# Hybrid layer: gated linear recurrence, pooling mixer, mixture of experts, gated embedding

A Trainium2 kernel in raw Bass, and a series of changes to it. Each change is traced through the code, then its result is given.

The kernel gives each engine its own instruction stream, and explicit semaphores order the streams. The sync queue loads 512-column weight pieces into six ring slots in the order of `FRONT`, and each load counts 16 on that slot's `landed` semaphore, except the first half of the first piece, which counts 16 on `first_landed`. The tensor engine writes eight PSUM banks; a use of a bank in the front part is counted on `filled` when its product ends and on `emptied` when the scalar or vector engine has read it. In the front part the two recurrence gates share one packed weight buffer, `gate_a`, and each gate bank carries half of each gate, which the scalar engine sorts into `r_` and `i_` before the vector engine scans. After that come the output projection, a loop over expert pairs repeated for as many passes as the routing needs, and the gated embedding.

## The inputs

The reference program's inputs, by name, type and shape:

~~~text
x_prompt: float32 [1, 256, 1024]
x_sample: float32 [8, 4, 1024]
p_prompt: float32 [1, 1, 256, 256]
p_sample: float32 [1, 8, 4, 256]
state_lru_h: float32 [1, 8, 1024]
state_conv: float32 [1, 8, 3, 1024]
state_pool: float32 [1, 8, 15, 1024]
g_mix: float32 [1, 1024]
w_in: float32 [1, 1024, 4096]
conv_w: float32 [1, 4, 1024]
conv_b: float32 [1, 1024]
w_rg_a: float32 [1, 16, 64, 64]
b_rg_a: float32 [1, 1024]
w_rg_x: float32 [1, 16, 64, 64]
b_rg_x: float32 [1, 1024]
lru_lambda: float32 [1, 1024]
pool_w: float32 [1, 4, 256, 256]
pool_scale: float32 [1, 1024]
w_proj_a: float32 [1, 1024, 1024]
w_proj_b: float32 [1, 1024, 1024]
w_out: float32 [1, 1024, 1024]
g_moe: float32 [1, 1024]
w_router: float32 [1, 1024, 32]
b_router: float32 [1, 32]
w_gate_up: float32 [1, 32, 1024, 2048]
b_gate_up: float32 [1, 32, 2048]
w_down: float32 [1, 32, 1024, 1024]
b_down: float32 [1, 32, 1024]
g_ple: float32 [1, 1024]
w_ple_gate: float32 [1, 1024, 1024]
w_ple: float32 [1, 256, 1024]
g_ple_post: float32 [1, 1024]
g_final: float32 [1024]
~~~

## The kernel

This version passes the check below. Parts that the changes do not touch are left out, as marked.

~~~python
from contextlib import ExitStack
import concourse.bass as bass
from concourse import mybir
ALU = mybir.AluOpType
ACT = mybir.ActivationFunctionType
AX = mybir.AxisListType
F32 = mybir.dt.float32
BF16 = mybir.dt.bfloat16
I32 = mybir.dt.int32
U32 = mybir.dt.uint32
P = 128
D = 1024
KC = D // P
SEQ = 256
DB, DS = 8, 4
NTOK = SEQ + DB * DS
TT = 3
ROWS = [128, 128, 32]
TAIL = 48
CONV = 4
PB = 15
PG = 4
WIN = [2, 4, 8, 16]
HIST = DB * (PB + 1 + CONV - 1)
PLE = 256
EPS = 1e-6
NE = 32
TOPK = 4
CAP = 64
PASSES = -(-NTOK // CAP)
NCH = NE * PASSES
LIMIT, ALPHA = 7.0, 1.702
XA_W = (CONV - 1) + SEQ + DB * (CONV - 1 + DS)
XC_W = XA_W - (CONV - 1)
XB_W = PB + SEQ + DB * (PB + DS)
SLOTS = 6
FRONT = [("in", 0, 0), ("in", 2, 1), ("in", 1, 2), ("in", 3, 3), ("in", 4, 4), ("in", 5, 5),
         ("in", 6, 0), ("in", 7, 1), ("b", 0, 2), ("b", 1, 3), ("a", 0, 4), ("a", 1, 5),
         ("out", 0, 0), ("out", 1, 1)]
MOE_SLOT = [2, 3, 4, 5, 0, 1]
CHUNK_BANK = {"gate": 0, "hT": 0, "xT": 1, "up": 1, "x": 2, "out": 2}
B_S, B_Y = 3, [4, 5, 6]
PAIRS = NE // 2
GATE_LOADS, SMALL_LOADS = 4, 3
GU_PIECES, PIECES = KC // 2, KC // 2 + 2
BIAS_PARTS = 3
BIAS_ROWS = BIAS_PARTS * NE
V_GMIX, V_CW, V_CB, V_BRA, V_BRX, V_LAM, V_PS, V_GMOE, V_GPLE = 0, 8, 40, 48, 56, 64, 72, 80, 88
NVEC = 96
def front_pieces():
    uses, turn = [0] * SLOTS, {}
    for w, j, s in FRONT:
        turn[(w, j)] = (s, uses[s])
        uses[s] += 1
    return turn
def z_order():
    out = []
    for p in range(4):
        out += [2 * p, 2 * p + 1, 8 + 2 * p, 9 + 2 * p]
    return out + list(range(16, 32))
# ... lines 61 to 63 left out
    def take(name, bank=None):
        if bank is None:
            bank = ring[at[0] % 4]
            at[0] += 1
        turns[name] = (bank, uses[bank])
        uses[bank] += 1
# ... lines 70 to 112 left out
def plan_tail():
    names = []
    for kind in ("x2T", "pg"):
        names += [(kind, t, h) for t in range(TT) for h in range(2)]
    return {name: (n % 8, n // 8) for n, name in enumerate(names)}
def chunk_turn(kind, n):
    turn = {"gate": 0, "hT": 1, "xT": 0, "up": 1, "x": -1, "out": 2}[kind]
    return CHUNK_BANK[kind], (max(0, 2 * n + turn) if isinstance(n, int) else n * 2 + turn)
def last_product(w, j):
    if w == "in":
        return ("z", [c for c in z_order() if c // 4 == j][-1])
    return ("out", j, TT - 1) if w == "out" else (w, 4 * j + 3)
def hybrid_layer(nc, x_prompt, x_sample, p_prompt, p_sample, state_lru_h, state_conv, state_pool,
# ... lines 126 to 132 left out
    with ctx:
        def sb(name, shape, dt=F32):
            return ctx.enter_context(nc.sbuf_tensor(name, shape, dt))
        def sem(name):
            return ctx.enter_context(nc.semaphore(name))
        ps = ctx.enter_context(nc.psum_tensor("ps", [P, 8, 512], F32))
# ... lines 139 to 226 left out
        square_tail = ring[:, MOE_SLOT[5], 0:2, :].rearrange("p a b -> p (a b)")
        landed = [sem(f"ring_landed{s}") for s in range(SLOTS)]
        filled = [sem(f"psum_filled{b}") for b in range(8)]
        emptied = [sem(f"psum_emptied{b}") for b in range(8)]
        x_landed = [sem(f"x_landed{t}") for t in range(TT)]
        piece_landed = [sem(f"piece_landed{q}") for q in range(PIECES)]
        piece_used_up = [sem(f"piece_used_up{q}") for q in range(PIECES)]
        vec_landed = [sem(f"vec_landed{i}") for i in range(2)]
        hist_landed = sem("hist_landed")
        gates_landed = sem("gates_landed")
        small_landed = sem("small_landed")
        consts_set = sem("consts_set")
        lam_abs = sem("lam_abs")
        lam_exp = sem("lam_exp")
        ones_set = sem("ones_set")
        diag_ready = sem("diag_ready")
        first_landed = sem("first_half_landed")
        xc_ready = sem("xc_ready")
        decay_ready = sem("decay_ready")
        decay_gated = sem("decay_gated")
        square_ready = sem("square_ready")
        mult_ready = sem("mult_ready")
        h_scanned = sem("h_scanned")
        ya_ready = sem("ya_ready")
        mixed_ready = sem("mixed_ready")
        merged_ready = sem("merged_ready")
        x_back = sem("x_back")
        state_stored = sem("state_stored")
        top_ready = sem("top_ready")
        member_ready = sem("member_ready")
        passes_ready = sem("passes_ready")
        sel_ready = sem("sel_ready")
# ... lines 259 to 290 left out
        def tok(t):
            return slice(t * P, t * P + ROWS[t])
        def prompt_samples(buf, pad):
            return buf[:, pad:pad + SEQ], \
                buf[:, pad + SEQ:pad + SEQ + DB * (pad + DS)].rearrange("p (b w) -> p b w", b=DB)
        def quarter(q):
            rows = ring[:, MOE_SLOT[q // 2], :, :].rearrange("p a b -> p (a b)").rearrange("p (k c) -> p k c", k=4)
            return rows[:, 2 * (q % 2):2 * (q % 2) + 2, :]
        def whole_piece(q):
            return ring[:, MOE_SLOT[q], :, :].rearrange("p a b -> p (a b)")
        def column_half(name):
            t, half = (name[2], name[1]) if name[0] == "out" else (name[1], name[2])
            at = ROWS[t] * half if t == TT - 1 else 0
            return slice(at, at + ROWS[t])
        def wait_filled(eng, name):
            bank, turn = turns[name]
            eng.wait_ge(filled[bank], turn + 1)
            return bank
        def wait_read(eng, name):
            bank, turn = turns[name]
            eng.wait_ge(emptied[bank], turn + 1)
        def begin_chunk(eng, kind, n):
            bank, turn = chunk_turn(kind, n)
            eng.wait_ge(emptied[bank], turn + bank_uses[bank])
            return bank
        def chunk_filled(eng, kind, n):
            bank, turn = chunk_turn(kind, n)
            eng.wait_ge(filled[bank], turn + (bank_uses[bank] + 1))
            return bank
        def chunk_read(eng, kind, n):
            bank, turn = chunk_turn(kind, n)
            eng.wait_ge(emptied[bank], turn + (bank_uses[bank] + 1))
        def pair_bank(i):
            return B_Y[i % 3], i // 3
        tail_turns = plan_tail()
        def wait_tail_filled(eng, name):
            bank, turn = tail_turns[name]
            eng.wait_ge(t_filled[bank], turn + 1)
            return bank
        def wait_tail_read(eng, name):
            bank, turn = tail_turns[name]
            eng.wait_ge(t_emptied[bank], turn + 1)
        class Chain:
            def __init__(self, eng, s):
                self.eng, self.s, self.n = eng, s, 0
            def __call__(self, ins):
                ins.then_inc(self.s, 1)
                self.n += 1
                return self.n
            def need(self, n):
                self.eng.wait_ge(self.s, n)
            def link(self, ins):
                self.need(self(ins))
        FRONT_IN = {"in": w_in[0], "a": w_proj_a[0], "b": w_proj_b[0], "out": w_out[0]}
# ... lines 345 to 347 left out
        def load_vectors(eng, part):
            for at, v in shares[part]:
                rows = v.rearrange("a (c p) -> (a c) p", p=P) if v is not conv_w \
                    else v.rearrange("a k (c p) -> (a k c) p", p=P)
                eng.dma_start(raw_vec[at:at + rows.shape[0], :], rows).then_inc(vec_landed[part], 16)
        block = ctx.enter_context(nc.Block())
        @block.sync
        def _(sp):
            def piece(dst_slot, src):
                return sp.dma_start(ring[:, dst_slot, :, :], src.rearrange("(k p) c -> p k c", p=P))
            def front_piece_used(w, j):
                bank, turn = turns[last_product(w, j)]
                sp.wait_ge(filled[bank], turn + 1)
            for t in range(2):
                sp.dma_start(x_tok[:, t, :], x_prompt[0, P * t:P * t + P, :]).then_inc(x_landed[t], 16)
            sp.dma_start(x_tok[0:32, 2, :], x_sample.rearrange("b t d -> (b t) d")).then_inc(x_landed[2], 16)
            def half_piece(k0):
                rows = FRONT_IN["in"][P * k0:P * k0 + 4 * P, 0:512].rearrange("(k p) c -> p k c", p=P)
                return sp.dma_start(ring[:, FRONT[0][2], k0:k0 + 4, :], rows)
            half_piece(0).then_inc(first_landed, 16)
            half_piece(4).then_inc(landed[FRONT[0][2]], 16)
            holder = {FRONT[0][2]: FRONT[0][:2]}
            for kind, w in enumerate((w_rg_a, w_rg_x)):
                heads = w[0].rearrange("(c q) i j -> q i c j", q=2)
                for q in range(2):
                    at = 64 * (q ^ kind)
                    sp.dma_start(gate_a[64 * q:64 * q + 64, :, at:at + 64], heads[q]).then_inc(gates_landed, 16)
            for w, j, s in FRONT[1:]:
                if (w, j) == ("in", 1):
                    sp.wait_ge(hist_landed, 16 * 3)
                    sp.dma_start(poolw[:], pool_w[0].rearrange("g (k p) c -> p g k c", p=P)).then_inc(small_landed, 16)
                    sp.dma_start(wrouter[:], w_router[0].rearrange("(k p) e -> p k e", p=P)).then_inc(small_landed, 16)
                    sp.dma_start(brouter[:], b_router[0:1, :].partition_broadcast(P)).then_inc(small_landed, 16)
                if s in holder:
                    front_piece_used(*holder[s])
                piece(s, FRONT_IN[w][:, 512 * j:512 * j + 512]).then_inc(landed[s], 16)
                holder[s] = (w, j)
            gu_rows = w_gate_up[0].rearrange("e k c -> (e k) c")
            dn_rows = w_down[0].rearrange("e k c -> (e k) c")
            def piece_used(q, n):
                if q == GU_PIECES - 1 or q == PIECES - 1:
                    chunk_filled(sp, "up" if q < GU_PIECES else "out", n - 1)
                else:
                    sp.wait_ge(piece_used_up[q], n)
            def expert_piece(q, e):
                if q < GU_PIECES:
                    src = gu_rows[bass.ds(e * D + 2 * P * q, 2 * P), :].rearrange("(p k) c -> p (k c)", k=2)
                else:
                    src = dn_rows[bass.ds(e * D + 4 * P * (q - GU_PIECES), 4 * P), :] \
                        .rearrange("(p k) c -> p (k c)", k=4)
                sp.dma_start(whole_piece(q), src).then_inc(piece_landed[q], 16)
            for q in range(PIECES):
                front_piece_used(*holder[MOE_SLOT[q]])
                expert_piece(q, 0)
            with sp.Fori(1, NE) as e:
                for q in range(PIECES):
                    piece_used(q, e)
                    expert_piece(q, e)
            sp.wait_ge(passes_ready, 1)
            passes = sp.value_load(passes_i[0:1, 0:1], min_val=1, max_val=PASSES)
            with sp.If(passes > 1):
# ... lines 409 to 417 left out
            for t in range(TT):
                sp.wait_ge(y_ready, t + 1)
                dst = y_prompt[0, P * t:P * t + P, :] if t < 2 else y_sample.rearrange("b t d -> (b t) d")
                sp.dma_start(dst, y_tok[0:ROWS[t], t, :]).then_inc(y_stored, 16)
            sp.wait_ge(y_stored, 16 * TT)
        @block.gpsimd
        def _(pool):
# ... lines 425 to 427 left out
            nc.gpsimd.affine_select(out=ident[:], in_=ident[:], compare_op=ALU.not_equal, fill=1.0, base=0,
                                    pattern=[[-1, P]], channel_multiplier=1).then_inc(consts_set, 1)
            nc.gpsimd.affine_select(out=before[:], in_=before[:], compare_op=ALU.is_gt, fill=0.0, base=0,
                                    pattern=[[1, P]], channel_multiplier=-1).then_inc(consts_set, 1)
            nc.gpsimd.memset(ones[:], 1.0).then_inc(consts_set, 1)
            nc.gpsimd.iota(iota_cap[:], pattern=[[1, CAP]], base=0, channel_multiplier=0,
                           allow_small_or_imprecise_dtypes=True).then_inc(consts_set, 1)
            nc.gpsimd.iota(iota_pass[:], pattern=[[CAP, PASSES]], base=0, channel_multiplier=0,
                           allow_small_or_imprecise_dtypes=True).then_inc(consts_set, 1)
            load_vectors(pool, 1)
            for dst, src in ((raw_hist[0:DB * PB, :], state_pool[0].rearrange("b t d -> (b t) d")),
# ... lines 439 to 485 left out
        def _(pe):
            def begin(name):
                bank, turn = turns[name]
                if turn:
                    pe.wait_ge(emptied[bank], turn)
                return bank
            def turn_block(bank, col, src, rows, width=P):
                return pe.transpose(ps[0:width, bank, col:col + rows], src, ident[0:rows, 0:rows])
            def product(name, pairs, out, ready=None):
                b = begin(name)
                for k, (lhs, rhs) in enumerate(pairs):
                    if ready is not None:
                        pe.wait_ge(ready, k + 1)
                    mm = pe.matmul(out(b), lhs, rhs, start=(k == 0), stop=(k == len(pairs) - 1))
                mm.then_inc(filled[b], 1)
            def wait_piece(w, j):
                s, turn = piece_turn[(w, j)]
                pe.wait_ge(landed[s], 16 * (turn + 1))
                return s
            def channel_block(name, s, c, rhs):
                col = (c % 4) * P
                if name == ("z", z_order()[0]):
                    b = begin(name)
                    for k in range(KC):
                        if k % 4 == 0:
                            pe.wait_ge(first_landed, 16) if k == 0 else pe.wait_ge(landed[s], 16)
                        wait_read(pe, ("uT", k))
                        mm = pe.matmul(ps[:, b, 0:NTOK], ring[:, s, k, col:col + P], rhs[:, k, :],
                                       start=(k == 0), stop=(k == KC - 1))
                    mm.then_inc(filled[b], 1)
                    return
                product(name, [(ring[:, s, k, col:col + P], rhs[:, k, :]) for k in range(KC)],
                        lambda b: ps[:, b, 0:NTOK])
            def column_products(kind, t, rows, weights):
                names = [("out", h, t) if kind == "out" else (kind, t, h) for h in range(2)]
                if t < TT - 1:
# ... lines 522 to 526 left out
                for k, row in enumerate(rows):
                    for name, w, b in zip(names, weights, banks):
                        mm = pe.matmul(ps[column_half(name), b, :], row, w[k], start=(k == 0),
                                       stop=(k == len(rows) - 1))
                        if k == len(rows) - 1:
                            mm.then_inc(filled[b], 1)
            pe.wait_ge(consts_set, 5)
            def turn_input(c, t):
                b = turns[("uT", c)][0]
                mm = turn_block(b, t * P, x_tok[0:ROWS[t], t, c * P:c * P + P], ROWS[t])
                if t == TT - 1:
                    mm.then_inc(filled[b], 1)
            for t in range(TT):
# ... lines 540 to 542 left out
                if t == 1:
                    pe.wait_ge(vec_landed[0], 16 * len(shares[0]))
                    b = begin("vec0")
                    turn_block(b, 0, raw_vec[0:V_LAM, :], V_LAM).then_inc(filled[b], 1)
# ... lines 547 to 552 left out
            mm.then_inc(filled[b], 1)
            begin(("uT", KC - 1))
            for t in range(TT):
                turn_input(KC - 1, t)
            def turn_histories():
                pe.wait_ge(hist_landed, 16 * 3)
                for i in range(3):
                    b = begin(("hist", i))
                    for c in range(3 * i, min(3 * i + 3, KC)):
                        turn_block(b, (c % 3) * HIST, raw_hist[:, c * P:c * P + P], P)
                        mm = turn_block(b, (c % 3) * HIST + P, raw_conv[0:24, c * P:c * P + P], 24)
                    mm.then_inc(filled[b], 1)
            seen = {0}
            for n, c in enumerate(z_order()):
                s, _ = piece_turn[("in", c // 4)]
                if c // 4 not in seen:
                    wait_piece("in", c // 4)
                    seen.add(c // 4)
                channel_block(("z", c), s, c, uT)
                if n == 0:
                    pe.wait_ge(vec_landed[1], 16 * len(shares[1]))
                    b = begin("vec1")
                    turn_block(b, 0, raw_vec[0:NVEC, :], NVEC).then_inc(filled[b], 1)
                    turn_histories()
                if n % 4 == 3 and n < 16:
                    p = n // 4
                    if p == 0:
                        pe.wait_ge(gates_landed, 16 * GATE_LOADS)
                    pe.wait_ge(xc_ready, p + 1)
                    for i in range(2):
                        for q in range(2):
                            own = slice(64 * q, 64 * q + 64)
                            product(("gate", p, 2 * i + q), [(gate_a[own, 2 * p + i, :], xc[own, i, :])],
                                    lambda b: ps[:, b, 0:XC_W])
                if n % 4 == 1 and 4 < n < 20:
                    g = n // 4 - 1
                    if g == 0:
                        pe.wait_ge(small_landed, 16 * SMALL_LOADS)
                    pe.wait_ge(mixed_ready, g + 1)
                    for e in range(2):
                        product(("pool", g, e),
                                [(poolw[:, g, k, e * P:e * P + P], mixed[:, k, :]) for k in range(2)],
                                lambda b: ps[:, b, 0:NTOK])
            pe.wait_ge(ya_ready, PG)
            def turn_state(i, src):
                for h in range(2):
                    b = begin(("state", i, h))
                    for c in range(4):
                        mm = turn_block(b, c * P, src[:, 4 * h + c, :], P, TAIL)
                    mm.then_inc(filled[b], 1)
# ... lines 603 to 620 left out
            def turn_residual(t):
                for h in range(2):
                    wait_read(pe, ("out", h, t))
                for h in range(2):
                    b = begin(("xT", t, h))
                    for c in range(4):
                        mm = turn_block(b, c * P, x_tok[0:ROWS[t], t, (4 * h + c) * P:(4 * h + c) * P + P], ROWS[t])
                    mm.then_inc(filled[b], 1)
            def router_logits(t):
                for h in range(2):
                    wait_read(pe, ("xT", t, h))
                M = min(ROWS[t], 64)
                for r in range(0, ROWS[t], M):
                    for k in range(KC):
                        mm = pe.matmul(ps[r:r + M, b, t * NE:t * NE + NE], uT[:, k, t * P + r:t * P + r + M],
                                       wrouter[:, k, :], start=(k == 0), stop=(k == KC - 1))
                return mm
# ... lines 638 to 650 left out
            def embed(t, halves):
                if t == TT - 1:
                    column_products("ple", t, [pT[:, k, tok(t)] for k in range(2)],
                                    [[wple[:, k, 512 * h:512 * h + 512] for k in range(2)] for h in range(2)])
                    return
                for h in halves:
                    product(("ple", t, h), [(pT[:, k, tok(t)], wple[:, k, 512 * h:512 * h + 512]) for k in range(2)],
                            lambda b: ps[0:ROWS[t], b, :])
# ... lines 659 to 669 left out
            def half(g):
                return slice(g * CAP, g * CAP + CAP)
            def gather(n):
                pe.wait_ge(sel_ready, n + 1)
                b = begin_chunk(pe, "x", n)
                for t in range(TT):
                    for g in range(2):
                        mm = pe.matmul(ps[half(g), b, :], sel[:, t, :], x_tok[:, t, 512 * g:512 * g + 512],
                                       start=(t == 0), stop=(t == TT - 1))
                mm.then_inc(filled[b], 1)
            def turn_rows(kind, n, blocks):
                b = begin_chunk(pe, kind, n)
                for j, block in enumerate(blocks):
                    mm = pe.transpose(ps[:, b, j * P:j * P + P], block, ident[:])
                mm.then_inc(filled[b], 1)
# ... lines 685 to 688 left out
            def begin_sums(kind, n, pick, at):
                b = begin_chunk(pe, kind, n)
                for g in range(2):
                    pe.matmul(ps[half(g), b, :], pick[0:BIAS_ROWS, :],
                              bias_parts[0:BIAS_ROWS, at + 512 * g:at + 512 * g + 512],
                              start=True, stop=False)
# ... lines 695 to 768 left out
            def begin_tail(name):
                bank, turn = tail_turns[name]
                if turn:
                    pe.wait_ge(t_emptied[bank], turn)
                return bank
# ... lines 774 to 782 left out
            def gate_rows(k, h):
                return quarter(k // 2)[:, k % 2, 512 * h:512 * h + 512]
# ... lines 785 to 798 left out
                        mm = pe.matmul(ps[column_half(("pg", t, h)), b, :], x2T[:, k, tok(t)],
                                       gate_rows(k, h), start=(k == 0), stop=(k == KC - 1))
                        if k == KC - 1:
                            mm.then_inc(t_filled[b], 1)
        @block.scalar
        def _(act):
            step = Chain(act, act_step)
            load_vectors(act, 0)
            def square_sums(g, t, src, scratch):
                nc.scalar.activation(scratch[0:ROWS[t], :], src, ACT.Square,
                                     accum_out=stat[0:ROWS[t], g, 0, t:t + 1]).then_inc(squares[g], 1)
            act.wait_ge(stat_set, 1)
            nc.scalar.activation(root_spare[:, 0:1], stat[:, 0, 2, 0:1], ACT.Sqrt)
            for t in (0, TT - 1):
                act.wait_ge(x_landed[t], 16)
                square_sums(0, t, x_tok[0:ROWS[t], t, :], u_tok[:, t, :])
            act.wait_ge(means[0], 1)
            nc.scalar.activation(stat[:, 0, 2, :], stat[:, 0, 1, :], ACT.Sqrt).then_inc(roots[0], 1)
            b = wait_filled(act, "rstd")
            nc.scalar.copy(rstd_row, ps[:, b, 0:NTOK]).then_inc(emptied[b], 1)
            act.wait_ge(lam_abs, 1)
            nc.scalar.activation(lam[:, 2, :], lam[:, 1, :], ACT.Exp, scale=-1.0).then_inc(lam_exp, 1)
            def z_block(name, buf, pad, hist, tail_buf):
                b = wait_filled(act, name)
                main, samples = prompt_samples(buf, pad)
                nc.scalar.copy(main, ps[:, b, 0:SEQ])
                nc.scalar.copy(samples[:, :, pad:], ps[:, b, SEQ:NTOK].rearrange("p (b t) -> p b t", b=DB))
                nc.scalar.copy(samples[:, :, 0:pad], hist.rearrange("p (b t) -> p b t", b=DB))
                nc.scalar.copy(tail_buf, ps[:, b, NTOK - TAIL:NTOK]).then_inc(emptied[b], 1)
            def z_lru(p, i):
                c = 2 * p + i
                z_block(("z", c), xa[:, p % 2, i * XA_W:(i + 1) * XA_W], CONV - 1, hist_conv[:, c, :],
                        tail_a[:, c, :])
            def z_pool(p, i):
                c = 2 * p + i
                act.wait_ge(mixed_ready, p) if p else act.wait_ge(pads_set, 1)
                z_block(("z", 8 + c), xb[:, i, :], PB, hist_pool[:, c, :], tail_b[:, c, :])
            def lru_gates(p):
                if p:
                    act.wait_ge(h_scanned, p)
                for kind, dst, bias in ((0, r_, V_BRA), (1, i_, V_BRX)):
                    for i in range(2):
                        c = 2 * p + i
                        for q in range(2):
                            b = wait_filled(act, ("gate", p, 2 * i + q))
                            own = slice(64 * q, 64 * q + 64)
                            src = own if kind == 0 else slice(64 - 64 * q, 128 - 64 * q)
                            ins = nc.scalar.activation(dst[own, i, :], ps[src, b, 0:XC_W], ACT.Sigmoid,
                                                       bias=vec[own, bias + c:bias + c + 1])
                            if kind == 0:
                                ins.then_inc(decay_gated, 1)
                            else:
                                ins.then_inc(emptied[b], 1)
                if p == 0:
                    act.wait_ge(lam_set, 1)
                for i in range(2):
                    act.wait_ge(decay_gated, 4 * p + 2 * i + 2)
                    nc.scalar.activation(a_[:, i, :], r_[:, i, :], ACT.Exp,
                                         scale=lam[:, 6, 2 * p + i:2 * p + i + 1])
                for i in range(2):
                    last = nc.scalar.activation(r_[:, i, :], r_[:, i, :], ACT.Tanh,
                                                scale=lam[:, 7, 2 * p + i:2 * p + i + 1])
                last.then_inc(decay_ready, 1)
            def lru_mult(p):
                act.wait_ge(square_ready, p + 1)
                nc.scalar.activation(r_.rearrange("p c w -> p (c w)"), xa[:, p % 2, 0:2 * XC_W], ACT.Sqrt) \
                    .then_inc(mult_ready, 1)
            def lru_out(p):
                act.wait_ge(h_scanned, p + 1)
                for i in range(2):
                    nc.scalar.copy(ya[:, 2 * p + i, 0:SEQ], xc[:, i, 0:SEQ])
                    last = nc.scalar.copy(ya[:, 2 * p + i, SEQ:NTOK].rearrange("p (b t) -> p b t", b=DB),
                                          xc[:, i, SEQ:XC_W].rearrange("p (b w) -> p b w", b=DB)[:, :, CONV - 1:])
                last.then_inc(ya_ready, 1)
            def pool_out(g):
                for e in range(2):
                    b = wait_filled(act, ("pool", g, e))
                    c = 2 * g + e
                    nc.scalar.activation(yb[:, c, :], ps[:, b, 0:NTOK], ACT.Identity,
                                         scale=vec[:, V_PS + c:V_PS + c + 1]).then_inc(emptied[b], 1)
            def z_gate(c):
                b = wait_filled(act, ("z", c))
                dst = ga[:, c - 16, :] if c < 24 else gb[:, c - 24, :]
                nc.scalar.activation(dst, ps[:, b, 0:NTOK], ACT.Sigmoid).then_inc(emptied[b], 1)
            for i in range(3):
                wait_read(act, ("hist", i))
# ... lines 885 to 902 left out
            for i in range(3):
                for h in range(2):
                    b = wait_filled(act, ("state", i, h))
                    dst = state_h[0:TAIL, 512 * h:512 * h + 512] if i == 2 else \
                        state_z[0:TAIL, i, 512 * h:512 * h + 512]
                    nc.scalar.copy(dst, ps[0:TAIL, b, :]).then_inc(emptied[b], 1)
            for t in range(TT):
                b = wait_filled(act, ("pT", t))
# ... lines 911 to 914 left out
            for i in range(BIAS_PARTS):
                rows = BIAS_ROWS - NE * i
                if i:
                    act.wait_ge(bias_rest, i)
                nc.scalar.copy(bias_parts[0:rows, :], bias[0:rows, :]).then_inc(bias_cast, 1)
            for t in range(TT):
                for half in range(2):
# ... lines 922 to 931 left out
            def embedded(t, h):
                b = wait_filled(act, ("ple", t, h))
                nc.scalar.copy(ple[0:ROWS[t], t, 512 * h:512 * h + 512], ps[column_half(("ple", t, h)), b, :]) \
                    .then_inc(emptied[b], 1)
            for t, h in ((0, 0), (0, 1), (2, 0), (2, 1), (1, 0)):
                embedded(t, h)
            def copy_inputs(n):
                b = chunk_filled(act, "x", n)
                nc.scalar.copy(x_rows, ps[:, b, :]).then_inc(emptied[b], 1)
            copy_inputs(0)
            embedded(1, 1)
            for t in range(TT):
                for h in range(2):
                    wait_read(act, ("ple", t, h))
                if t:
                    act.wait_ge(squares[2], t)
                square_sums(2, t, ple[0:ROWS[t], t, :], square_row)
            act.wait_ge(means[2], 1)
            nc.scalar.activation(stat[:, 2, 2, :], stat[:, 2, 1, :], ACT.Sqrt).then_inc(roots[2], 1)
            act.wait_ge(squares[1], TT)
            for t in range(TT):
                nc.scalar.copy(x2[0:ROWS[t], t, :], x_tok[0:ROWS[t], t, :]).then_inc(x1_copied, 1)
            act.wait_ge(passes_ready, 1)
            passes = act.value_load(passes_i[0:1, 0:1], min_val=1, max_val=PASSES)
            with act.Fori(0, passes) as c:
                with act.Fori(0, PAIRS) as e2:
                    m = c * PAIRS + e2
                    for i in range(2):
                        n = m * 2 + i
                        chunk_read(act, "gate", n)
                        nc.scalar.activation(sg, gate, ACT.Sigmoid, scale=ALPHA).then_inc(sig_ready, 1)
                        copy_inputs(n + 1)
                        if i == 1:
# ... lines 965 to 969 left out
                        nc.scalar.copy(rows[:, 0:512], ps[0:CAP, b, :])
                        nc.scalar.copy(rows[:, 512:1024], ps[CAP:2 * CAP, b, :]).then_inc(emptied[b], 1)
            for t in range(TT):
                for i in range(2 * TT):
# ... lines 974 to 976 left out
                if t:
                    act.wait_ge(squares[3], t)
                square_sums(3, t, x2[0:ROWS[t], t, :], square_tail)
            act.wait_ge(means[3], 1)
            nc.scalar.activation(stat[:, 3, 2, :], stat[:, 3, 1, :], ACT.Sqrt).then_inc(roots[3], 1)
            act.wait_ge(x2_squared, 1)
            for t in range(TT):
                R = ROWS[t]
                if t:
                    act.wait_ge(x3_ready, t)
                for half in range(2):
                    b = wait_tail_filled(act, ("pg", t, half))
                    nc.scalar.activation(sig[0:R, half, :], ps[column_half(("pg", t, half)), b, :], ACT.Sigmoid,
                                         scale=stat[0:R, 3, 3, t:t + 1]).then_inc(t_emptied[b], 1)
                nc.scalar.activation(root_spare[0:R, t:t + 1], stat[0:R, 3, 3, t:t + 1], ACT.Sqrt)
                act.wait_ge(x3_ready, t + 1)
                square_sums(4, t, x2[0:R, t, :], square_tail)
                act.wait_ge(means[4], t + 1)
                nc.scalar.activation(stat[0:R, 4, 2, t:t + 1], stat[0:R, 4, 1, t:t + 1], ACT.Sqrt) \
                    .then_inc(roots[4], 1)
                if t < TT - 1:
                    nc.scalar.activation(sig_spare[0:R, t:t + 1], stat[0:R, 3, 3, t:t + 1], ACT.Sigmoid)
        @block.vector
        def _(dve):
            step = Chain(dve, dve_step)
            V = nc.vector
            V.memset(stat[:], 1.0).then_inc(stat_set, 1)
            V.memset(ones_f, 1.0).then_inc(ones_set, 1)
            V.memset(topf[:], -1.0)
            V.memset(wts[:], 1.0)
            for k in range(PB):
                V.memset(inv_count[:, k:k + 1], 1.0 / (k + 1))
            step.link(V.memset(xa[:].rearrange("p b (c w) -> p (b c) w", c=2)[:, :, 0:CONV - 1], 0.0))
            def mean(g, rows, cols):
                V.tensor_scalar(stat[0:rows, g, 1, cols], stat[0:rows, g, 0, cols], 1.0 / D, EPS,
                                ALU.mult, ALU.add).then_inc(means[g], 1)
            dve.wait_ge(x_landed[1], 16)
            step.link(V.tensor_tensor(u_tok[:, 1, :], x_tok[:, 1, :], x_tok[:, 1, :], ALU.mult))
            step.link(V.tensor_reduce(stat[:, 0, 0, 1:2], u_tok[:, 1, :], AX.X, ALU.add))
            dve.wait_ge(squares[0], TT - 1)
            mean(0, P, slice(0, TT))
            dve.wait_ge(roots[0], 1)
            step.link(V.reciprocal(stat[:, 0, 3, :], stat[:, 0, 2, :]))
            dve.wait_ge(consts_set, 5)
            for t in range(TT):
                R = ROWS[t]
                V.tensor_scalar(rstd_diag[0:R, tok(t)], ident[0:R, 0:R], stat[0:R, 0, 3, t:t + 1], None,
                                ALU.mult).then_inc(diag_ready, 1)
            b = wait_filled(dve, "vec0")
            V.tensor_copy(vec[:, 0:V_LAM], ps[:, b, 0:V_LAM]).then_inc(emptied[b], 1)
            wait_read(dve, "vec0")
            wait_read(dve, "rstd")
            for c in range(KC):
                b = wait_filled(dve, ("uT", c))
                V.scalar_tensor_tensor(out=uT[:, c, :], in0=ps[:, b, 0:NTOK], scalar=vec[:, V_GMIX + c:V_GMIX + c + 1],
                                       in1=rstd_row, op0=ALU.mult, op1=ALU.mult).then_inc(emptied[b], 1)
            V.memset(xb[:, :, 0:PB], 0.0).then_inc(pads_set, 1)
            b = wait_filled(dve, "vec1")
            V.tensor_copy(vec[:, V_LAM:NVEC], ps[:, b, V_LAM:NVEC]).then_inc(emptied[b], 1)
            wait_read(dve, "vec1")
            for i in range(BIAS_PARTS):
# ... lines 1038 to 1046 left out
            L = [lam[:, k, :] for k in range(12)]
# ... lines 1048 to 1063 left out
            def conv(p):
# ... lines 1065 to 1069 left out
                for k in range(CONV):
                    for i in range(2):
# ... lines 1072 to 1081 left out
                        if k == CONV - 1 and i == 1:
                            ins.then_inc(xc_ready, 1)
                        else:
                            before_[i] = step(ins)
# ... lines 1086 to 1104 left out
                    own = [prompt_samples(t[:, i, :], PB)[1][:, :, PB:] for t in (src, xb)]
                    last = V.scalar_tensor_tensor(out=mixed[:, i, SEQ:].rearrange("p (b t) -> p b t", b=DB),
                                                  in0=own[0], scalar=1.0 / w, in1=own[1],
                                                  op0=ALU.mult, op1=ALU.subtract)
                last.then_inc(mixed_ready, 1)
            def lru(p):
                dve.wait_ge(decay_ready, p + 1)
                sq = xa[:, p % 2, 0:2 * XC_W]
                flat = [t.rearrange("p c w -> p (c w)") for t in (a_, r_, i_, xc)]
                step.link(V.tensor_tensor(sq, flat[0], flat[0], ALU.mult))
                V.scalar_tensor_tensor(out=sq, in0=sq, scalar=1.0, in1=flat[1], op0=ALU.add, op1=ALU.mult) \
                    .then_inc(square_ready, 1)
                for i in range(4):
                    wait_read(dve, ("gate", p, i))
                step(V.tensor_tensor(flat[2], flat[2], flat[3], ALU.mult))
                step(V.memset(a_[:, :, SEQ:].rearrange("p c (b w) -> p c b w", b=DB)[:, :, :, CONV - 2:CONV - 1], 0.0))
                dve.wait_ge(mult_ready, p + 1)
                step(V.memset(xa[:, p % 2, :].rearrange("p (c w) -> p c w", c=2)[:, :, 0:CONV - 1], 0.0))
                step.link(V.memset(r_[:, :, 0:1], 1.0))
                step.link(V.tensor_tensor(flat[2], flat[2], flat[1], ALU.mult))
                step.link(V.tensor_copy(i_[:, :, SEQ:].rearrange("p c (b w) -> p c b w", b=DB)[:, :, :, CONV - 2],
                                        hist_h[:, 2 * p:2 * p + 2, :]))
                for i in range(2):
                    last = V.tensor_tensor_scan(out=xc[:, i, :], data0=a_[:, i, :], data1=i_[:, i, :], initial=0.0,
                                                op0=ALU.mult, op1=ALU.add)
                last.then_inc(h_scanned, 1)
# ... lines 1131 to 1134 left out
            dve.wait_ge(mixed_ready, PG)
            V.memset(x_tok[:, TT - 1, :], 0.0).then_inc(x_cleared, 1)
            for c in range(KC):
                b = wait_filled(dve, ("b", c))
                wait_read(dve, ("z", 24 + c))
                V.tensor_tensor(gb[:, c, :], gb[:, c, :], ps[:, b, 0:NTOK], ALU.mult).then_inc(emptied[b], 1)
            for c in range(KC):
                b = wait_filled(dve, ("a", c))
                wait_read(dve, ("z", 16 + c))
                V.tensor_tensor(ga[:, c, :], ga[:, c, :], ps[:, b, 0:NTOK], ALU.mult).then_inc(emptied[b], 1)
                wait_read(dve, ("a", c))
                V.tensor_tensor(ga[:, c, :], ga[:, c, :], gb[:, c, :], ALU.add).then_inc(merged_ready, 1)
# ... lines 1147 to 1151 left out
            dve.wait_ge(x_back, 16 * TT)
            def turned(dst, bank, t, at):
                return V.tensor_tensor(dst, ps[:, bank, :].rearrange("p (c t) -> p c t", c=4)[:, :, 0:ROWS[t]],
                                       vec[:, at:at + 4].unsqueeze(2).to_broadcast([P, 4, ROWS[t]]), ALU.mult)
            def inverse_root(g, t):
                R = ROWS[t]
                dve.wait_ge(squares[g], t + 1)
                mean(g, R, slice(t, t + 1))
                dve.wait_ge(roots[g], t + 1)
                return V.reciprocal(stat[0:R, g, 3, t:t + 1], stat[0:R, g, 2, t:t + 1])
            def add_out(t):
                for half in range(2):
                    b = wait_filled(dve, ("out", half, t))
                    x_half = x_tok[0:ROWS[t], t, 512 * half:512 * half + 512]
                    V.tensor_tensor(x_half, x_half, ps[column_half(("out", half, t)), b, :], ALU.add) \
                        .then_inc(emptied[b], 1)
            def channels_of(t):
                for h in range(2):
                    b = wait_filled(dve, ("xT", t, h))
                    turned(uT[:, 4 * h:4 * h + 4, tok(t)], b, t, V_GMOE + 4 * h).then_inc(emptied[b], 1)
            add_out(0)
            add_out(1)
# ... lines 1174 to 1183 left out
            for t in range(TT):
                R = ROWS[t]
# ... lines 1186 to 1214 left out
            def select(n):
                for t in range(TT):
                    last = V.tensor_scalar(sel[:, t, :], iota_cap[:], slot[:, t, bass.ds(n, 1)]
                                           if not isinstance(n, int) else slot[:, t, n:n + 1],
                                           stat[:, 1, 3, t:t + 1], ALU.is_equal, ALU.mult)
                last.then_inc(sel_ready, 1)
            def pick_expert(dst, e):
                col = expert_col[0:BIAS_ROWS, bass.ds(e, 1)] if not isinstance(e, int) else expert_col[0:BIAS_ROWS, e:e + 1]
                return V.tensor_copy(dst[0:BIAS_ROWS, :], col.to_broadcast([BIAS_ROWS, CAP]))
# ... lines 1224 to 1242 left out
            def by_channel(bank):
                return ps[:, bank, :].rearrange("p (j g s) -> p g j s", j=4, g=2)
            def in_halves(buf):
                return buf.rearrange("p (g j) s -> p g j s", g=2)
            def gathered(n):
                b = chunk_filled(dve, "xT", n)
                V.tensor_tensor(in_halves(xg), by_channel(b), in_halves(xg_gain), ALU.mult).then_inc(emptied[b], 1)
# ... lines 1250 to 1256 left out
            for t in range(TT):
                R = ROWS[t]
# ... lines 1259 to 1312 left out
            for t in range(TT):
                R = ROWS[t]
# ... lines 1315 to 1326 left out
_INS = ["x_prompt", "x_sample", "p_prompt", "p_sample", "state_lru_h", "state_conv", "state_pool", "g_mix", "w_in",
# ... lines 1328 to 1330 left out
_OUTS = [(1, SEQ, D), (DB, DS, D), (1, 1, D), (1, 1, CONV - 1, D), (1, 1, PB, D),
         (1, DB, D), (1, DB, CONV - 1, D), (1, DB, PB, D)]
def kernel(**inputs):
# ... lines 1334 to 1339 left out
    for name in _INS:
        a = _np.ascontiguousarray(inputs[name])
        arrays[f"in_{name}"] = a
        args.append(nc.dram_tensor(f"in_{name}", a.shape, _mybir.dt.from_np(a.dtype), kind="ExternalInput").ap())
    for i, shape in enumerate(_OUTS):
        args.append(nc.dram_tensor(f"out_{i}", shape, F32, kind="ExternalOutput").ap())
# ... lines 1346 to 1349 left out
~~~

## The check

Each version is built for the chip and then run in the instruction-level simulator with its race detector on. The run must end, and the outputs must be finite and agree with the reference within bounds. A version can fail by a data race (a PSUM bank conflict among them), a semaphore race, a deadlock, NaN or inf, wrong values, a read of memory that it has not written, or a refusal by the build. The simulator fills memory that was never written with NaN and refuses most reads of bytes that still belong to an earlier tile.

## Change 1, to the kernel above

~~~diff
--- before.py
+++ after.py
@@ -236,6 +236,7 @@
         gates_landed = sem("gates_landed")
         small_landed = sem("small_landed")
         consts_set = sem("consts_set")
+        gates_zeroed = sem("gates_zeroed")
         lam_abs = sem("lam_abs")
         lam_exp = sem("lam_exp")
         ones_set = sem("ones_set")
@@ -243,7 +244,6 @@
         first_landed = sem("first_half_landed")
         xc_ready = sem("xc_ready")
         decay_ready = sem("decay_ready")
-        decay_gated = sem("decay_gated")
         square_ready = sem("square_ready")
         mult_ready = sem("mult_ready")
         h_scanned = sem("h_scanned")
@@ -367,12 +367,15 @@
             half_piece(0).then_inc(first_landed, 16)
             half_piece(4).then_inc(landed[FRONT[0][2]], 16)
             holder = {FRONT[0][2]: FRONT[0][:2]}
-            for kind, w in enumerate((w_rg_a, w_rg_x)):
+            sp.wait_ge(gates_zeroed, 2)
+            for dst, w in ((gate_a, w_rg_a), (gate_x, w_rg_x)):
                 heads = w[0].rearrange("(c q) i j -> q i c j", q=2)
                 for q in range(2):
-                    at = 64 * (q ^ kind)
-                    sp.dma_start(gate_a[64 * q:64 * q + 64, :, at:at + 64], heads[q]).then_inc(gates_landed, 16)
-            for w, j, s in FRONT[1:]:
+                    sp.dma_start(dst[64 * q:64 * q + 64, :, 64 * q:64 * q + 64], heads[q]).then_inc(gates_landed, 16)
+            for i in range(2):
+                sp.wait_ge(vec_landed[i], 16 * len(shares[i]))
+            holder = {}
+            for w, j, s in FRONT:
                 if (w, j) == ("in", 1):
                     sp.wait_ge(hist_landed, 16 * 3)
                     sp.dma_start(poolw[:], pool_w[0].rearrange("g (k p) c -> p g k c", p=P)).then_inc(small_landed, 16)
@@ -579,11 +582,10 @@
                     if p == 0:
                         pe.wait_ge(gates_landed, 16 * GATE_LOADS)
                     pe.wait_ge(xc_ready, p + 1)
-                    for i in range(2):
-                        for q in range(2):
-                            own = slice(64 * q, 64 * q + 64)
-                            product(("gate", p, 2 * i + q), [(gate_a[own, 2 * p + i, :], xc[own, i, :])],
-                                    lambda b: ps[:, b, 0:XC_W])
+                    for i in range(4):
+                        w = gate_a if i < 2 else gate_x
+                        product(("gate", p, i), [(w[:, 2 * p + i % 2, :], xc[:, i % 2, :])],
+                                lambda b: ps[:, b, 0:XC_W])
                 if n % 4 == 1 and 4 < n < 20:
                     g = n // 4 - 1
                     if g == 0:
@@ -836,23 +838,16 @@
             def lru_gates(p):
                 if p:
                     act.wait_ge(h_scanned, p)
-                for kind, dst, bias in ((0, r_, V_BRA), (1, i_, V_BRX)):
-                    for i in range(2):
-                        c = 2 * p + i
-                        for q in range(2):
-                            b = wait_filled(act, ("gate", p, 2 * i + q))
-                            own = slice(64 * q, 64 * q + 64)
-                            src = own if kind == 0 else slice(64 - 64 * q, 128 - 64 * q)
-                            ins = nc.scalar.activation(dst[own, i, :], ps[src, b, 0:XC_W], ACT.Sigmoid,
-                                                       bias=vec[own, bias + c:bias + c + 1])
-                            if kind == 0:
-                                ins.then_inc(decay_gated, 1)
-                            else:
-                                ins.then_inc(emptied[b], 1)
+                for i in range(4):
+                    b = wait_filled(act, ("gate", p, i))
+                    c = 2 * p + i % 2
+                    dst, bias = (r_, V_BRA) if i < 2 else (i_, V_BRX)
+                    nc.scalar.activation(dst[:, i % 2, :], ps[:, b, 0:XC_W], ACT.Sigmoid,
+                                         bias=vec[:, bias + c:bias + c + 1]).then_inc(emptied[b], 1)
                 if p == 0:
                     act.wait_ge(lam_set, 1)
                 for i in range(2):
-                    act.wait_ge(decay_gated, 4 * p + 2 * i + 2)
+                    wait_read(act, ("gate", p, i))
                     nc.scalar.activation(a_[:, i, :], r_[:, i, :], ACT.Exp,
                                          scale=lam[:, 6, 2 * p + i:2 * p + i + 1])
                 for i in range(2):
@@ -1002,6 +997,8 @@
             V = nc.vector
             V.memset(stat[:], 1.0).then_inc(stat_set, 1)
             V.memset(ones_f, 1.0).then_inc(ones_set, 1)
+            V.memset(gate_a[:], 0.0).then_inc(gates_zeroed, 1)
+            V.memset(gate_x[:], 0.0).then_inc(gates_zeroed, 1)
             V.memset(topf[:], -1.0)
             V.memset(wts[:], 1.0)
             for k in range(PB):
@@ -1114,8 +1111,8 @@
                 step.link(V.tensor_tensor(sq, flat[0], flat[0], ALU.mult))
                 V.scalar_tensor_tensor(out=sq, in0=sq, scalar=1.0, in1=flat[1], op0=ALU.add, op1=ALU.mult) \
                     .then_inc(square_ready, 1)
-                for i in range(4):
-                    wait_read(dve, ("gate", p, i))
+                for i in range(2):
+                    wait_read(dve, ("gate", p, 2 + i))
                 step(V.tensor_tensor(flat[2], flat[2], flat[3], ALU.mult))
                 step(V.memset(a_[:, :, SEQ:].rearrange("p c (b w) -> p c b w", b=DB)[:, :, :, CONV - 2:CONV - 1], 0.0))
                 dve.wait_ge(mult_ready, p + 1)
~~~

The change moves the gates to two zeroed block-diagonal buffers, makes the sync queue wait on `vec_landed`, and runs its load loop over all of `FRONT` with an empty `holder`. Two things are to be checked: whether the writes into `FRONT[0]`'s ring slot and its `landed` count agree with the reads and waits on that slot, and whether `emptied` orders the sigmoids before the readers of `r_` and `i_`.

`FRONT[0]` is `("in", 0, 0)`: `half_piece(0)` and `half_piece(4)` write the two halves of ring slot 0, adding 16 to `first_landed` and 16 to `landed[0]`. The sync queue then waits only on `gates_zeroed` and `vec_landed`. With `holder = {}` the test `if s in holder` is false at slot 0, so `piece` writes all eight blocks of that slot again. The Trainium skill ("DMA: Bandwidth & Descriptors") states that one queue does not order the writes of two DMAs; the completion semaphore does. No wait on `first_landed` stands between, so the new write of `ring` races `half_piece(0)`.

The count is a second fault. The duplicate lifts `landed[0]` to 32, the value `wait_piece("in", 6)` awaits for the slot's next use. That wait belongs to block 24, long after the double write is issued.

Each gate sigmoid adds 1 to `emptied[b]`. `wait_read(act, ("gate", p, i))` precedes each `Exp` of `r_`, and the vector engine waits for gate banks 2 and 3 before reading `i_`. That place holds.

Verdict: it fails with a data race.

Result: the version failed with a data race.

~~~text
RaceCondition: Single-core race (core 0)
WRITE(ring) without proper synchronization with prior op WRITE(ring) that updates first_half_landed to 16, but this WRITE only waited on first_half_landed >= 0. Both are SDMA packets (numbered per (queue, engine) ring, over the whole run, in the order their producers registered them): prior is packets on HWDGE queue of SP (qSPDynamicHW) engines 0,1,2,3,4,5,6,7,8,9,10,11,12,13,14,15 (#3 on engine 0); current is packets on HWDGE queue of SP (qSPDynamicHW) engines 0,1,2,3,4,5,6,7,8,9,10,11,12,13,14,15 (#9 on engine 0): same ring (engine 0), but no packet from #3 up to (not including) #9 carries D [cut]
[cut]
~~~

## Change 2, to the kernel above

~~~diff
--- before.py
+++ after.py
@@ -579,11 +579,10 @@
                     if p == 0:
                         pe.wait_ge(gates_landed, 16 * GATE_LOADS)
                     pe.wait_ge(xc_ready, p + 1)
-                    for i in range(2):
-                        for q in range(2):
-                            own = slice(64 * q, 64 * q + 64)
-                            product(("gate", p, 2 * i + q), [(gate_a[own, 2 * p + i, :], xc[own, i, :])],
-                                    lambda b: ps[:, b, 0:XC_W])
+                    for i in range(4):
+                        w = gate_a if i < 2 else gate_x
+                        product(("gate", p, i), [(w[:, 2 * p + i % 2, :], xc[:, i % 2, :])],
+                                lambda b: ps[:, b, 0:XC_W])
                 if n % 4 == 1 and 4 < n < 20:
                     g = n // 4 - 1
                     if g == 0:
@@ -808,14 +807,13 @@
                 nc.scalar.activation(scratch[0:ROWS[t], :], src, ACT.Square,
                                      accum_out=stat[0:ROWS[t], g, 0, t:t + 1]).then_inc(squares[g], 1)
             act.wait_ge(stat_set, 1)
-            nc.scalar.activation(root_spare[:, 0:1], stat[:, 0, 2, 0:1], ACT.Sqrt)
-            for t in (0, TT - 1):
+            for t in range(TT):
                 act.wait_ge(x_landed[t], 16)
-                square_sums(0, t, x_tok[0:ROWS[t], t, :], u_tok[:, t, :])
+                if t:
+                    act.wait_ge(squares[0], t)
+                square_sums(0, t, x_tok[0:ROWS[t], t, :], work[:, 0, 0:D])
             act.wait_ge(means[0], 1)
             nc.scalar.activation(stat[:, 0, 2, :], stat[:, 0, 1, :], ACT.Sqrt).then_inc(roots[0], 1)
-            b = wait_filled(act, "rstd")
-            nc.scalar.copy(rstd_row, ps[:, b, 0:NTOK]).then_inc(emptied[b], 1)
             act.wait_ge(lam_abs, 1)
             nc.scalar.activation(lam[:, 2, :], lam[:, 1, :], ACT.Exp, scale=-1.0).then_inc(lam_exp, 1)
             def z_block(name, buf, pad, hist, tail_buf):
~~~

The change computes the gate products from full-height `gate_a` and `gate_x`, puts all three first-norm square sums on the scalar engine with scratch in `work`, and deletes its copy into `rstd_row`. Two things are to be checked: whether `gate_a` and `gate_x` hold the weights those products assume, and whether `rstd_row` is written and the `emptied` count behind `wait_read(dve, "rstd")` is reached.

The four loads that `gates_landed` counts all address `gate_a`. Rows 0:64 hold `w_rg_a` in columns 0:64 and `w_rg_x` in 64:128; rows 64:128 hold them exchanged. A 128-row product therefore adds one head's `w_rg_a` terms to the other's `w_rg_x` terms, and `gate_x` lies outside the counted loads. This place is wrong.

The deleted `nc.scalar.copy(rstd_row, ...)` carried the write of `rstd_row` and that use's increment of `emptied[b]`. Any later use of the bank needs the same count in `begin`, so `wait_read(dve, "rstd")` would never pass.

Both faults lie behind an earlier one. The scalar loop now includes t = 1, where `accum_out` writes `stat[:, 0, 0, 1:2]`. The vector engine still writes that column with `V.tensor_reduce(stat[:, 0, 0, 1:2], u_tok[:, 1, :], AX.X, ALU.add)`. It has waited only on `x_landed[1]` and `dve_step`; its wait on `squares[0]` comes after. Nothing orders the two writes of `stat`, and they race before `roots[0]`, the `rstd` wait or any gate product is reached.

Verdict: it fails with a data race.

Result: the version failed with a data race.

~~~text
RaceCondition: Single-core race (core 0)
WRITE(stat) without proper synchronization with prior op WRITE(stat) which is Activation instruction #7, but this WRITE is only synchronized with Activation instructions through #0.
Prior Instruction I-1552 : ACT Activation wait:S[squares0]>=1 out=[dt.float32@work_set:[[11520, 128], [1, 1024]], dt.float32@stat_set+1:[[60, 128], [1, 1]]] in=[dt.float32@x_tok_set+1024:[[3072, 128], [1, 1024]], 0, 1, 0] func=ActivationFunctionType.Square  update:S[squares0]++1
Current Instruction I-2047 : DVE TensorReduce wait:S[dve_step]>=2 out=[dt.float32@stat_set+1:[[60, 128], [1, 1]]] in=[dt.float32@u_tok_set+1024:[[3072, 128], [1, 1024]]] op=AluOpType.add axis=AxisListType.X  update:S[dve_step]++1
~~~

## Change 3, to the kernel above

~~~diff
--- before.py
+++ after.py
@@ -236,6 +236,7 @@
         gates_landed = sem("gates_landed")
         small_landed = sem("small_landed")
         consts_set = sem("consts_set")
+        gates_zeroed = sem("gates_zeroed")
         lam_abs = sem("lam_abs")
         lam_exp = sem("lam_exp")
         ones_set = sem("ones_set")
@@ -243,7 +244,6 @@
         first_landed = sem("first_half_landed")
         xc_ready = sem("xc_ready")
         decay_ready = sem("decay_ready")
-        decay_gated = sem("decay_gated")
         square_ready = sem("square_ready")
         mult_ready = sem("mult_ready")
         h_scanned = sem("h_scanned")
@@ -367,11 +367,11 @@
             half_piece(0).then_inc(first_landed, 16)
             half_piece(4).then_inc(landed[FRONT[0][2]], 16)
             holder = {FRONT[0][2]: FRONT[0][:2]}
-            for kind, w in enumerate((w_rg_a, w_rg_x)):
+            sp.wait_ge(gates_zeroed, 2)
+            for dst, w in ((gate_a, w_rg_a), (gate_x, w_rg_x)):
                 heads = w[0].rearrange("(c q) i j -> q i c j", q=2)
                 for q in range(2):
-                    at = 64 * (q ^ kind)
-                    sp.dma_start(gate_a[64 * q:64 * q + 64, :, at:at + 64], heads[q]).then_inc(gates_landed, 16)
+                    sp.dma_start(dst[64 * q:64 * q + 64, :, 64 * q:64 * q + 64], heads[q]).then_inc(gates_landed, 16)
             for w, j, s in FRONT[1:]:
                 if (w, j) == ("in", 1):
                     sp.wait_ge(hist_landed, 16 * 3)
@@ -579,11 +579,10 @@
                     if p == 0:
                         pe.wait_ge(gates_landed, 16 * GATE_LOADS)
                     pe.wait_ge(xc_ready, p + 1)
-                    for i in range(2):
-                        for q in range(2):
-                            own = slice(64 * q, 64 * q + 64)
-                            product(("gate", p, 2 * i + q), [(gate_a[own, 2 * p + i, :], xc[own, i, :])],
-                                    lambda b: ps[:, b, 0:XC_W])
+                    for i in range(4):
+                        w = gate_a if i < 2 else gate_x
+                        product(("gate", p, i), [(w[:, 2 * p + i % 2, :], xc[:, i % 2, :])],
+                                lambda b: ps[:, b, 0:XC_W])
                 if n % 4 == 1 and 4 < n < 20:
                     g = n // 4 - 1
                     if g == 0:
@@ -836,23 +835,16 @@
             def lru_gates(p):
                 if p:
                     act.wait_ge(h_scanned, p)
-                for kind, dst, bias in ((0, r_, V_BRA), (1, i_, V_BRX)):
-                    for i in range(2):
-                        c = 2 * p + i
-                        for q in range(2):
-                            b = wait_filled(act, ("gate", p, 2 * i + q))
-                            own = slice(64 * q, 64 * q + 64)
-                            src = own if kind == 0 else slice(64 - 64 * q, 128 - 64 * q)
-                            ins = nc.scalar.activation(dst[own, i, :], ps[src, b, 0:XC_W], ACT.Sigmoid,
-                                                       bias=vec[own, bias + c:bias + c + 1])
-                            if kind == 0:
-                                ins.then_inc(decay_gated, 1)
-                            else:
-                                ins.then_inc(emptied[b], 1)
+                for i in range(4):
+                    b = wait_filled(act, ("gate", p, i))
+                    c = 2 * p + i % 2
+                    dst, bias = (r_, V_BRA) if i < 2 else (i_, V_BRX)
+                    nc.scalar.activation(dst[:, i % 2, :], ps[:, b, 0:XC_W], ACT.Sigmoid,
+                                         bias=vec[:, bias + c:bias + c + 1]).then_inc(emptied[b], 1)
                 if p == 0:
                     act.wait_ge(lam_set, 1)
                 for i in range(2):
-                    act.wait_ge(decay_gated, 4 * p + 2 * i + 2)
+                    wait_read(act, ("gate", p, i))
                     nc.scalar.activation(a_[:, i, :], r_[:, i, :], ACT.Exp,
                                          scale=lam[:, 6, 2 * p + i:2 * p + i + 1])
                 for i in range(2):
@@ -1002,6 +994,8 @@
             V = nc.vector
             V.memset(stat[:], 1.0).then_inc(stat_set, 1)
             V.memset(ones_f, 1.0).then_inc(ones_set, 1)
+            V.memset(gate_a[:], 0.0).then_inc(gates_zeroed, 1)
+            V.memset(gate_x[:], 0.0).then_inc(gates_zeroed, 1)
             V.memset(topf[:], -1.0)
             V.memset(wts[:], 1.0)
             for k in range(PB):
@@ -1114,8 +1108,8 @@
                 step.link(V.tensor_tensor(sq, flat[0], flat[0], ALU.mult))
                 V.scalar_tensor_tensor(out=sq, in0=sq, scalar=1.0, in1=flat[1], op0=ALU.add, op1=ALU.mult) \
                     .then_inc(square_ready, 1)
-                for i in range(4):
-                    wait_read(dve, ("gate", p, i))
+                for i in range(2):
+                    wait_read(dve, ("gate", p, 2 + i))
                 step(V.tensor_tensor(flat[2], flat[2], flat[3], ALU.mult))
                 step(V.memset(a_[:, :, SEQ:].rearrange("p c (b w) -> p c b w", b=DB)[:, :, :, CONV - 2:CONV - 1], 0.0))
                 dve.wait_ge(mult_ready, p + 1)
~~~

The change stores the gate weights block-diagonally in `gate_a` and `gate_x`, zeroed by the vector engine, and computes each gate block with one full-height product and one sigmoid. Two things are to be checked: whether `gates_zeroed` orders both memsets before the weight loads, and whether the `emptied` waits that replace `decay_gated` cover every write of `r_` and `i_` before its reader.

Both memsets stand ahead of the vector engine's first wait, and each adds 1 to `gates_zeroed`. `sp.wait_ge(gates_zeroed, 2)` needs both, and the four loads follow it on the sync queue. A load fills rows and columns `64 * q:64 * q + 64`, so the off-diagonal quarters stay zero and a 128-row product keeps the two heads apart. The loads add 64, which `pe.wait_ge(gates_landed, 16 * GATE_LOADS)` awaits. The order holds.

Sigmoids 0 and 1 write `r_[:, 0, :]` and `r_[:, 1, :]`; sigmoids 2 and 3 write `i_`. Each adds 1 to its bank's `emptied`, and `begin` lets the bank be refilled only after that, so `turn + 1` stands for that sigmoid. `wait_read(act, ("gate", p, i))` precedes `Exp` i. `decay_ready` sits on the second `Tanh`; the Trainium skill ("PSUM — Partial Sum Buffer") gives ScalarE a strict FIFO queue, so it covers `a_` and `r_` for the vector engine, as it did before the change. Reads of `i_` follow the waits on gate banks 2 and 3. From p = 1, `act.wait_ge(h_scanned, p)` keeps new sigmoids behind the previous scan.

Verdict: it passes the check.

Result: the version passed the check.

## Change 4, on top of change 3

~~~diff
--- before.py
+++ after.py
@@ -562,7 +562,9 @@
                         turn_block(b, (c % 3) * HIST, raw_hist[:, c * P:c * P + P], P)
                         mm = turn_block(b, (c % 3) * HIST + P, raw_conv[0:24, c * P:c * P + P], 24)
                     mm.then_inc(filled[b], 1)
-            seen = {0}
+            wait_read(pe, ("uT", KC - 2))
+            wait_read(pe, ("uT", KC - 1))
+            seen = set()
             for n, c in enumerate(z_order()):
                 s, _ = piece_turn[("in", c // 4)]
                 if c // 4 not in seen:
~~~

The change makes the tensor engine wait, before the `z_order()` loop, until the last two `uT` banks are read, and starts `seen` empty so that `wait_piece` also runs for the first input piece. Two things are to be checked: whether both `wait_read` counts can be reached without later tensor-engine work, and whether `first_landed` and `landed` together cover both halves of that piece before its products read them.

The vector engine's `V.scalar_tensor_tensor` in `for c in range(KC)` adds 1 to the `emptied` count of bank `("uT", c)`. That loop stands behind its waits on `"vec0"` and `"rstd"` and ahead of `"vec1"`. On the tensor engine the first `channel_block` call already holds `wait_read(pe, ("uT", k))` for k = 0 to 7. Its only signal, `mm.then_inc(filled[b], 1)`, comes after k = 7. Between the new waits and those for k = 6 and 7 the tensor engine signals nothing, so no engine can depend on work that is now held back. Both counts are reached.

`front_pieces()` gives `("in", 0)` slot 0, turn 0, and `z_order()[0]` is 0. With `seen` empty, `wait_piece("in", 0)` waits for `landed[0]` at 16. `half_piece(4)` supplies that 16, with no sync wait in front of it; the slot's next load, `("in", 6)`, comes only after `front_piece_used`. `channel_block` then waits for `first_landed` at 16 before k = 0, which covers blocks 0 to 3, and its `landed[s]` wait at k = 4 is already met. Both halves have landed before any product reads them.

Verdict: it passes the check.

Result: the version passed the check.
